# A change to a kernel

A Trainium2 kernel in raw Bass. Each change is traced through the code before it is run; then its result is given, and at the end why.

## The inputs

From the reference program:

~~~python
D_MODEL = 1024
BATCH = 1
SEQ = 256
DEPTH = 2
N_META = 16
Q_BLOCK = 128
ROPE_THETA = 500000.0
RMS_EPS = 1e-6
MLA_HEADS = 8
MLA_NOPE = 64
MLA_ROPE = 32
MLA_V = 64
MLA_Q_RANK = 384
MLA_KV_RANK = 256
DIFF_HEADS = 4
DIFF_DH = 64
DIFF_ROPE = DIFF_DH // 4
D_FF = -(-(8 * D_MODEL) // (3 * 256)) * 256
COL_Q_LAT = MLA_Q_RANK
COL_KV_LAT = MLA_KV_RANK
COL_K_ROPE = MLA_ROPE
COL_DIFF_Q = DIFF_HEADS * 2 * DIFF_DH
COL_DIFF_K = DIFF_HEADS * 2 * DIFF_DH
COL_DIFF_V = DIFF_HEADS * 2 * DIFF_DH
COL_GATE_A = D_MODEL
COL_GATE_B = D_MODEL
IN_COLS = COL_Q_LAT + COL_KV_LAT + COL_K_ROPE + COL_DIFF_Q + COL_DIFF_K + COL_DIFF_V + COL_GATE_A + COL_GATE_B
kernel_name = "hybrid_mla_diffattn_gated_block"
_drawn_inputs = setup_inputs
def setup_inputs(seed: int = 0) -> dict:
    key = jax.random.key(seed)
    ks = jax.random.split(key, 20)
    f32 = jnp.float32
    def w(k, shape, fan_in):
        return jax.random.normal(k, shape, f32) * (fan_in ** -0.5)
    def gain(k, shape):
        return 1.0 + 0.02 * jax.random.normal(k, shape, f32)
    return {
        "x": jax.random.normal(ks[0], (BATCH, SEQ, D_MODEL), f32),
        "meta_tokens": jax.random.normal(ks[1], (N_META, D_MODEL), f32),
        "norm_mix_pre": gain(ks[2], (DEPTH, D_MODEL)),
        "norm_mix_post": gain(ks[3], (DEPTH, D_MODEL)),
        "norm_ffn_pre": gain(ks[4], (DEPTH, D_MODEL)),
        "norm_ffn_post": gain(ks[5], (DEPTH, D_MODEL)),
        "w_in": w(ks[6], (DEPTH, D_MODEL, IN_COLS), D_MODEL),
        "mla_q_norm": gain(ks[7], (DEPTH, MLA_Q_RANK)),
        "mla_kv_norm": gain(ks[8], (DEPTH, MLA_KV_RANK)),
        "mla_w_uq": w(ks[9], (DEPTH, MLA_Q_RANK, MLA_HEADS * (MLA_NOPE + MLA_ROPE)), MLA_Q_RANK),
        "mla_w_ukv": w(ks[10], (DEPTH, MLA_KV_RANK, MLA_HEADS * (MLA_NOPE + MLA_V)), MLA_KV_RANK),
        "w_o_mla": w(ks[11], (DEPTH, MLA_HEADS * MLA_V, D_MODEL), MLA_HEADS * MLA_V),
        "diff_lambda": 0.1 * jax.random.normal(ks[12], (DEPTH, 4, DIFF_DH), f32),
        "diff_subln": gain(ks[13], (DEPTH, 2 * DIFF_DH)),
        "w_o_diff": w(ks[14], (DEPTH, DIFF_HEADS * 2 * DIFF_DH, D_MODEL), DIFF_HEADS * 2 * DIFF_DH),
        "w_out": w(ks[15], (DEPTH, D_MODEL, D_MODEL), D_MODEL),
        "w_gate_up": w(ks[16], (DEPTH, D_MODEL, 2 * D_FF), D_MODEL),
        "w_down": w(ks[17], (DEPTH, D_FF, D_MODEL), D_FF),
    }
def setup_inputs(seed=0):
    import zlib
    import numpy as np
    out = dict(_drawn_inputs(seed))
    spreads = {}
    factors = {'norm_ffn_post': 3.379,
     'mla_q_norm': 8.0,
     'mla_kv_norm': 7.302,
     'diff_lambda': 8.0,
     'diff_subln': 7.788}
    for name, (base, spread) in spreads.items():
        noise = np.random.default_rng([zlib.crc32(name.encode()), seed]).standard_normal(out[name].shape)
        drawn = base * np.exp(spread * noise) if base else spread * noise
        out[name] = __import__('jax').numpy.asarray(drawn.astype(out[name].dtype))
    for name, factor in factors.items():
        out[name] = (out[name] * factor).astype(out[name].dtype)
    return out
~~~

## The kernel

This version passes the check below. Parts that the changes do not touch are left out, as marked.

~~~python
import concourse.bass as bass
from concourse import mybir
from contextlib import ExitStack
import math
import numpy as np
P = 128
D_MODEL, SEQ, DEPTH, N_META = 1024, 256, 2, 16
TOK = SEQ + N_META
MLA_HEADS, NOPE, ROPE, MLA_V = 8, 64, 32, 64
Q_RANK, KV_RANK = 384, 256
DIFF_HEADS, DIFF_DH = 4, 64
DIFF_ROPE = DIFF_DH // 4
D_FF = -(-(8 * D_MODEL) // (3 * 256)) * 256
THETA, EPS = 500000.0, 1e-6
MLA_SCALE = 1.0 / math.sqrt(NOPE + ROPE)
DIFF_SCALE = 1.0 / math.sqrt(DIFF_DH)
LAM_INIT = [0.8 - 0.6 * math.exp(-0.3 * l) for l in range(DEPTH)]
MASKED = -1e30
KC = D_MODEL // P
QC, KVC = Q_RANK // P, KV_RANK // P
FC = D_FF // P
HW = NOPE + ROPE
DOWN_SPLIT = (6, 6, 5, 5)
SLOT = 8 * P
RING, RAW, AHEAD, BANKS = 8, 4, 6, 4
HI_AHEAD = AHEAD + 1
CH = [(0, 16), (16, 144), (144, 272)]
KEYS = [(0, 128), (128, 256), (256, 272)]
B0, B1, A0, A1 = 0, 272, 272, 416
HEAD_SUMS = 448
UNITS = DIFF_HEADS + MLA_HEADS
MAPS = 2 * DIFF_HEADS + MLA_HEADS
def first_map(u):
    return 2 * u if u < DIFF_HEADS else u + DIFF_HEADS
def token_chunks(t0):
    return [c for c in CH if c[0] >= t0]
NORMS = 7
PRE_MIX, NQ, NKV, NDIFF, POST_MIX, PRE_FFN, POST_FFN = range(NORMS)
PE_ADDS = {PRE_MIX, POST_MIX, PRE_FFN, POST_FFN}
LAST_NORM = NORMS * DEPTH - 1
CHUNKS = {PRE_MIX: KC, NQ: QC, NKV: KVC, POST_MIX: KC, PRE_FFN: KC, POST_FFN: KC}
ENDS = {"lat": [1] * 6, "dq": [1] * 4, "dk": [1] * 4, "dv": [1] * 4, "uq": [2, 2, 2], "ukv": [4, 4],
        "gate": [1] * 16, "oa": [2] * 4, "ob": [2] * 4, "out": [1] * 8, "gu": [1] * (2 * FC),
        "down": [0, 0, 0, 1] * KC}
TURNS = [("uq", 0), ("dv", 0), ("uq", 1), ("dv", 1), ("uq", 2), ("dv", 2), ("ukv", 0), ("dv", 3), ("ukv", 1)]
O_DQ = Q_RANK + KV_RANK + ROPE
O_DK = O_DQ + DIFF_HEADS * 2 * DIFF_DH
O_DV = O_DK + DIFF_HEADS * 2 * DIFF_DH
O_G = O_DV + DIFF_HEADS * 2 * DIFF_DH
G_MIXPRE, G_MIXPOST, G_FFNPRE, G_FFNPOST, G_Q, G_KV, G_SUB = 0, 8, 16, 24, 32, 35, 37
GAINS = 38
C_ID, C_MASK, C_MASKM, C_COSD, C_SIND, C_COSM, C_SINM = 0, 128, 256, 512, 784, 1056, 1328
C_ALL = 1600
class Plan:
    def __init__(self):
# ... lines 56 to 75 left out
        for l in range(DEPTH):
            for k in range(NORMS):
                if k in CHUNKS:
                    K = l * NORMS + k
# ... lines 80 to 87 left out
def build_trunk(nc: bass.Bass, xT, weights, gains, lam_in, consts, outT):
    f32, f32r, bf16 = mybir.dt.float32, mybir.dt.float32r, mybir.dt.bfloat16
    ALU, ACT, AX = mybir.AluOpType, mybir.ActivationFunctionType, mybir.AxisListType
    plan = Plan()
    ctx = ExitStack()
    with ctx:
        base = -(-nc.sbuf_base // 32) * 32
        def place(at, tensors):
            made = []
            for name, shape, dt in tensors:
                size = int(np.prod(shape[1:])) * (2 if dt == bf16 else 4)
                made.append(nc.alloc_sbuf_tensor_at(name, shape, dt, offset=at))
                at += -(-size // 32) * 32
            return made, at
# ... lines 102 to 115 left out
        (q_t, dqk, v_tok, gates), at = place(att0, [
            ("q_t", [P, MLA_HEADS, TOK], f32), ("dqk_t", [P, 8, TOK], f32),
            ("v_tok", [P, 3, 1024], f32), ("gates", [P, 16, TOK], f32)])
# ... lines 119 to 142 left out
        ident = cst[:, 0:P]
        cos_d, sin_d, cos_m, sin_m = (cst[:, P + TOK * i:P + TOK * (i + 1)] for i in range(4))
        stage = y[:, 0:2, 0:256]
        eps = small[:, 0:1]
# ... lines 147 to 150 left out
        rec = [small[:, 32 + 12 * i:44 + 12 * i] for i in range(2)]
# ... lines 152 to 156 left out
        idle_act = small[:, 91:92]
        gsub = small[:, 88:90]
        lam_raw = b_t.rearrange("p a b -> p (a b)")[:, 0:4 * DEPTH * DIFF_DH]
        ps = [ctx.enter_context(nc.psum_tensor(f"bank{i}", [P, 512], f32)) for i in range(8)]
        def sem(name):
            return ctx.enter_context(nc.semaphore(name))
# ... lines 163 to 168 left out
        pe_done, tile_free = sem("pe_done"), sem("tile_free")
        dve_step = sem("dve_step")
        warm_ready, const_ready, lam_ready, lam_exp = sem("warm_ready"), sem("const_ready"), sem("lam_ready"), sem("lam_exp")
        sq_ready, sq_added = sem("sq_ready"), sem("sq_added")
        norm_sum, norm_std, norm_rec, norm_bc, norm_ready = (sem(n) for n in ("norm_sum", "norm_std", "norm_rec", "norm_bc", "norm_ready"))
        r_ready, h_hi, h_lo = sem("r_ready"), sem("h_hi_ready"), sem("h_lo_ready")
        lat_ready_hi, lat_ready_lo = sem("lat_hi_ready"), sem("lat_lo_ready")
        rope_in, rope_done, kr_ready, k_copied, q_placed = (sem(n) for n in ("rope_in", "rope_done", "kr_ready", "k_copied", "q_placed"))
        v_ready, v_copied = sem("v_ready"), sem("v_copied")
        meta_half, meta_scores, meta_shift, meta_exp, meta_probs, meta_pt, meta_copied = (sem(n) for n in ("meta_half", "meta_scores", "meta_shift", "meta_exp", "meta_probs", "meta_pt", "meta_copied"))
        scores_ready, negmax_ready, exp_ready, probs_ready = (sem(n) for n in ("scores_ready", "negmax_ready", "exp_ready", "probs_ready"))
        pt_ready, pt_copied, pv_ready, out_hi, out_copied = (sem(n) for n in ("pt_ready", "pt_copied", "pv_ready", "out_hi", "out_copied"))
        od_squared, od_ready, od_hi_ready, od_lo_ready = sem("od_squared"), sem("od_ready"), sem("od_hi_ready"), sem("od_lo_ready")
        sig_ready, mix_ready, mix_hi, mix_lo = sem("sig_ready"), sem("mix_ready"), sem("mix_hi"), sem("mix_lo")
        silu_done, ff_prod, ff_hi_ready, ff_lo_ready = sem("silu_done"), sem("ff_prod"), sem("ff_hi_ready"), sem("ff_lo_ready")
        block = ctx.enter_context(nc.Block())
        def T0(l):
            return 0 if l < DEPTH - 1 else N_META
        def boundary_from(b):
            return N_META if b >= 2 * DEPTH - 1 else 0
        @block.sync
        def _(sp):
            def load(n, width, i=None, per=0):
                m = n if i is None else n + per * i
                if n >= RAW:
                    sp.wait_ge(lo_ready, m - RAW + 1)
                src = weights[bass.ds(m * P, P), 0:width] if i is not None else weights[m * P:(m + 1) * P, 0:width]
                sp.dma_start(w_raw[:, n % RAW, 0:width], src).then_inc(raw_in[n % RAW], 16)
            xc = xT.rearrange("p (k t) -> p k t", k=KC)
            sp.dma_start(gain[:, :, :], gains.rearrange("p (l g) -> p l g", l=DEPTH)).then_inc(gain_in, 16)
            two = weights[0:2 * P, :].rearrange("(s p) c -> p s c", s=2)
            for q in range(4):
                sp.dma_start(r[:, 2 * q:2 * q + 2, :], xc[:, 2 * q:2 * q + 2, :]).then_inc(x_in[q], 16)
                if q in (0, 2):
                    at = q * SLOT // 4
                    sp.dma_start(w_raw[:, 0:2, at:at + SLOT // 2], two[:, :, at:at + SLOT // 2]).then_inc(half_in[q // 2], 16)
            sp.dma_start(cst[:, 0:P], consts[:, 0:P]).then_inc(id_in, 16)
            load(2, SLOT)
            load(3, SLOT)
            load(4, SLOT)
            sp.dma_start(cst[:, P:], consts[:, 512:C_ALL]).then_inc(tables_in, 16)
            load(5, SLOT)
            sp.dma_start(stage, consts[:, P:512 + P].rearrange("p (a b) -> p a b", a=2)[:, :, 0:256]).then_inc(mask_in, 16)
            sp.dma_start(lam_raw, lam_in).then_inc(mask_in, 16)
            first = 6
            for l in range(DEPTH):
                d0 = plan.slot[l, "down", 0]
                whole = (d0 - first) // RING
                with sp.Fori(0, whole) as i:
                    for j in range(RING):
                        load(first + j, SLOT, i, RING)
                for n in range(first + whole * RING, d0):
                    load(n, SLOT)
                with sp.Fori(0, KC // 2) as i:
                    for j in range(RING):
                        load(d0 + j, DOWN_SPLIT[j % 4] * P, i, RING)
                first = d0 + 4 * KC
            out = outT.rearrange("p (k t) -> p k t", k=KC)
            for c in range(0, KC, 2):
                sp.wait_ge(r_ready, KC * (2 * DEPTH - 1) + c // 2 + 1)
                sp.dma_start(out[:, c:c + 2, :], r[:, c:c + 2, N_META:TOK]).then_inc(out_done, 16)
            sp.wait_ge(out_done, 16 * KC // 2)
        @block.scalar
        def _(act):
            def split(n, i=None, per=0):
                if n >= plan.slots:
                    return
                u, v = (0, 0) if i is None else (per * i, 4 * per * i)
                act.wait_ge(raw_in[n % RAW], 16 * (n // RAW + (n % RAW >= 2)) + v)
                if n >= RING:
                    act.wait_ge(pe_done, plan.slot_done[n - RING] + u)
                act.activation(w_hi[:, n % RING, :], w_raw[:, n % RAW, :], ACT.Copy).then_inc(hi_ready, 1)
            def square(K, c, src, t0):
                if c == 0:
                    if K >= 2:
                        act.wait_ge(norm_sum, K - 1)
                    dst = acc[:, K % 2, t0:]
                else:
                    if plan.sq_free[K, c]:
                        how, value = plan.sq_free[K, c]
                        act.wait_ge(sq_added if how == "add" else norm_sum, value)
                    dst = sq[:, plan.sq_place[K, c], t0:]
                act.activation(dst, src, ACT.Square).then_inc(sq_ready, 1)
            def root(K, bank, width, t0, heads=1, col=0):
                act.wait_ge(norm_sum, K + 1)
                if K >= 2:
                    act.wait_ge(norm_rec, K - 1)
                n = heads * len(token_chunks(t0))
                act.activation(std[K % 2][:, 0:n], ps[bank][:, col:col + n], ACT.Sqrt, bias=eps, scale=1.0 / width).then_inc(norm_std, 1)
            def boundary(b, K, g, l):
                t0 = boundary_from(b)
                for c in range(KC):
                    act.wait_ge(r_ready, KC * (b - 1) + c + 1)
                    act.activation(hh[:, c, t0:], r[:, c, t0:], ACT.Copy, scale=gain[:, l, g + c:g + c + 1]).then_inc(h_hi, 1)
                    square(K, c, r[:, c, t0:], t0)
            act.wait_ge(const_ready, 1)
            act.activation(idle_act, eps, ACT.Sqrt)
            act.wait_ge(gain_in, 16)
            def first_hi(*chunks):
                for c in chunks:
                    act.wait_ge(x_in[c // 2], 16)
                    act.activation(hh[:, c, :], r[:, c, :], ACT.Copy, scale=gain[:, 0, G_MIXPRE + c:G_MIXPRE + c + 1]).then_inc(h_hi, 1)
            def quarter_split(q):
                act.wait_ge(half_in[q // 2], 16)
                cols = slice(q * SLOT // 4, (q + 1) * SLOT // 4)
                act.activation(w_hi[:, 0:2, cols], w_raw[:, 0:2, cols], ACT.Copy).then_inc(hi_ready if q == 3 else quarter_hi, 2 if q == 3 else 1)
            def first_squares(*chunks):
                for c in chunks:
                    square(0, c, r[:, c, :], 0)
# ... lines 278 to 291 left out
            for l in range(DEPTH):
                t0, K0 = T0(l), NORMS * l
                S = lambda name, i=0: plan.slot[l, name, i]
                TL = lambda name, i=0: plan.tile[l, name, i]
# ... lines 296 to 333 left out
                def v_evac(g):
                    act.wait_ge(v_ready, 3 * l + g + 1)
                    for c, (a, b) in enumerate(KEYS):
                        n = b - a
                        if g == 0:
                            act.activation(v_tok[0:n, c, 0:512], ps[4 + c][0:n, :], ACT.Copy).then_inc(v_copied, 1)
                        else:
                            act.activation(v_tok[0:n, c, 512 + 256 * (g - 1):768 + 256 * (g - 1)], ps[4 + c][0:n, 0:256], ACT.Copy).then_inc(v_copied, 1)
                def exps(u):
                    maps = [(4, 0, 0), (5, 1, 2)] if u < DIFF_HEADS else [(4 + u % 2, u % 2, 0)]
                    scale = DIFF_SCALE if u < DIFF_HEADS else MLA_SCALE
                    for m, (bank, e, s) in enumerate(maps):
                        act.wait_ge(negmax_ready, MAPS * l + first_map(u) + m + 1)
                        for part, (a, b) in enumerate(((B0, B1), (A0, A1))):
                            last = act.activation(e_t[:, e, a:b], ps[bank][:, a:b], ACT.Exp, bias=mx[u % 2][:, s + part:s + part + 1],
                                                  scale=scale, accum_out=sm[u % 2][:, s + part:s + part + 1])
                        last.then_inc(exp_ready, 1)
                def hi_out(u):
                    if u < DIFF_HEADS:
                        return
                    h = u - DIFF_HEADS
                    o = 64 * (h % 2)
                    act.wait_ge(pv_ready, UNITS * l + u + 1)
                    act.activation(am_hi[o:o + 64, h // 2, t0:], ps[7][o:o + 64, t0:TOK], ACT.Copy).then_inc(out_hi, 1)
                def pt_evac(u):
                    act.wait_ge(pt_ready, UNITS * l + u + 1)
                    b = u % 2
                    act.activation(pt_edge[:, b, :], ps[6][0:16, 384:416], ACT.Copy)
                    act.activation(pt[:, b, :], ps[6][:, 0:384], ACT.Copy).then_inc(pt_copied, 1)
                for i in range(16):
                    u = i - 4
# ... lines 365 to 371 left out
                            act.activation(pm[:, 1, 128:256], pm[:, 0, 128:256], ACT.Exp, scale=DIFF_SCALE).then_inc(meta_exp, 1)
                        continue
                    exps(u)
                    if u >= 1:
                        hi_out(u - 1)
                    split(S("gate") + i + HI_AHEAD)
                    if u == 0 and l == 0:
                        act.wait_ge(meta_pt, 1)
                        act.activation(ptm[:, :, :], ps[7][0:16, 256:256 + 16 * UNITS].rearrange("p (a b) -> p a b", a=UNITS), ACT.Copy).then_inc(meta_copied, 1)
                    pt_evac(u)
                    if u == 5:
                        act.wait_ge(out_copied, UNITS * l + 4)
                        act.activation(b_t[:, :, t0:], od[:, :, t0:], ACT.Square).then_inc(od_squared, 1)
                hi_out(UNITS - 1)
                K = K0 + NDIFF
                root(K, 6, 2 * DIFF_DH, t0, DIFF_HEADS, HEAD_SUMS)
                for half in range(2):
                    act.wait_ge(tile_free, TL("gate") + 8 * half + 8)
                    act.activation(gates[:, 8 * half:8 * half + 8, t0:], gates[:, 8 * half:8 * half + 8, t0:], ACT.Sigmoid).then_inc(sig_ready, 1)
                    split(S("oa") + half + HI_AHEAD)
                for i in range(2, 4):
                    split(S("oa") + i + HI_AHEAD)
                    for d in range(2 * i - 4, 2 * i - 2):
                        act.wait_ge(od_ready, DIFF_HEADS * l + d + 1)
                        act.activation(od_hi[:, d, t0:], od[:, d, t0:], ACT.Copy, scale=gsub[:, l:l + 1]).then_inc(od_hi_ready, 1)
                def square_tile(K, t, m):
                    if m == KC - 2:
                        act.activation(idle_act, eps, ACT.Sqrt)
                    if m < KC - 1 and K != LAST_NORM:
                        act.wait_ge(tile_free, t + 1)
                        square(K, m, y[:, m, t0:], t0)
                    else:
                        act.wait_ge(pe_done, plan.tile_done[t])
                        square(K, m, ps[t % BANKS][:, t0:TOK], t0)
                def mix_split(m):
                    act.wait_ge(mix_ready, KC * l + m + 1)
                    act.activation(hh[:, m, t0:], gates[:, 8 + m, t0:], ACT.Copy).then_inc(mix_hi, 1)
                for i in range(4):
                    split(S("ob") + i + HI_AHEAD)
# ... lines 411 to 418 left out
                def pair(j, i=None, first=False):
# ... lines 420 to 423 left out
                    J = FC * l + j
                    split(s + HI_AHEAD, i, per)
                    if not first:
                        hi_ff(j - 1, i)
                    act.wait_ge(tile_free, t + 1 + o)
                    if J >= 2:
                        act.wait_ge(ff_prod, J - 1 + p)
                    act.activation(sbuf_[:, j % 2, t0:], gbuf[:, j % 2, t0:], ACT.Silu).then_inc(silu_done, 1)
                    split(s + 1 + HI_AHEAD, i, per)
                def hi_ff(j, i=None):
                    p = 0 if i is None else 4 * i
                    act.wait_ge(ff_prod, FC * l + j + 1 + p)
                    dst = ff_hi[:, j, t0:] if i is None else ff_hi[:, bass.ds(4 * i + j, 1), t0:]
                    src = pbuf[:, j % 2, t0:] if i is None else pbuf[:, j % 2:j % 2 + 1, t0:]
                    act.activation(dst, src, ACT.Copy).then_inc(ff_hi_ready, 1)
                pair(0, first=True)
                pair(1)
# ... lines 441 to 443 left out
                hi_ff(21)
                TD, SD = TL("down"), S("down")
                for m in range(KC):
                    for j in range(4):
                        split(SD + 4 * m + j + HI_AHEAD)
                    square_tile(K0 + POST_FFN, TD + m, m)
                root(K0 + POST_FFN, 7, D_MODEL, t0)
                if l < DEPTH - 1:
                    boundary(2 * l + 2, K0 + NORMS + PRE_MIX, G_MIXPRE, l + 1)
        @block.gpsimd
        def _(pool):
            def sum_squares(K, t0):
                for c in range(1, CHUNKS[K % NORMS] - (K % NORMS in PE_ADDS)):
                    pool.wait_ge(sq_ready, plan.sq0[K] + c + 1)
                    if c > 1:
                        pool.wait_ge(sq_added, plan.add0[K] + c - 1)
                    pool.tensor_tensor(acc[:, K % 2, t0:], acc[:, K % 2, t0:], sq[:, plan.sq_place[K, c], t0:], ALU.add).then_inc(sq_added, 1)
            def rope_add(l, i, dst, src):
                if i == 0:
                    pool.wait_ge(sq_added, plan.add0[NORMS * l + NKV] + KVC - 1)
                else:
                    pool.wait_ge(rope_done, 4 * l + i)
                pool.wait_ge(rope_in, 4 * l + i + 1)
                pool.tensor_tensor(dst, dst, src, ALU.add).then_inc(rope_done, 1)
            sum_squares(0, 0)
            for l in range(DEPTH):
                t0, K0 = T0(l), NORMS * l
                sum_squares(K0 + NQ, t0)
                sum_squares(K0 + NKV, 0)
                rope_add(l, 0, krope[64:96, :], b_t[64:96, 0, :])
                rope_add(l, 1, dqk[:, 0:4, t0:], rot["dq"][:, :, t0:])
                rope_add(l, 2, dqk[:, 4:8, :], rot["dk"])
                rope_add(l, 3, q_rot[:, :, t0:], rot["uq"][:, :, t0:])
                pool.wait_ge(rope_done, 4 * (l + 1))
                for m in range(KC):
                    pool.wait_ge(tile_free, plan.tile[l, "ob", m] + 1)
                    pool.tensor_tensor(gates[:, 8 + m, t0:], gates[:, 8 + m, t0:], gates[:, m, t0:], ALU.add).then_inc(mix_ready, 1)
                sum_squares(K0 + POST_MIX, t0)
                sum_squares(K0 + PRE_FFN, t0)
                def product(j, i=None):
                    o = 0 if i is None else RING * i
                    p = 0 if i is None else 4 * i
                    J = FC * l + j
                    pool.wait_ge(silu_done, J + 1 + p)
                    pool.wait_ge(tile_free, plan.tile[l, "gu", 0] + 2 * j + 2 + o)
                    if J >= 2:
                        pool.wait_ge(ff_lo_ready, J - 1 + p)
                    pool.tensor_tensor(pbuf[:, j % 2, t0:], sbuf_[:, j % 2, t0:], ubuf[:, j % 2, t0:], ALU.mult).then_inc(ff_prod, 1)
                product(0)
                product(1)
                with pool.Fori(0, 5) as i:
                    for j in range(2, 6):
                        product(j, i)
                sum_squares(K0 + POST_FFN, t0)
                if l < DEPTH - 1:
                    sum_squares(K0 + NORMS + PRE_MIX, 0)
        @block.vector
        def _(dve):
            steps = [0]
            def step(ins):
                steps[0] += 1
                ins.then_inc(dve_step, 1)
                return steps[0]
            def after(v):
                dve.wait_ge(dve_step, v)
            def split(n, i=None, per=0):
                if n >= plan.slots:
                    return
                u = 0 if i is None else per * i
                dve.wait_ge(hi_ready, n + 1 + u)
                dve.tensor_tensor(w_lo[:, n % RING, :], w_raw[:, n % RAW, :], w_hi[:, n % RING, :].bitcast(f32),
                                  ALU.subtract).then_inc(lo_ready, 1)
            def recip(K, t0, heads=1):
                n = heads * len(token_chunks(t0))
                dve.wait_ge(norm_std, K + 1)
                if K >= 2:
                    dve.wait_ge(norm_bc, K - 1)
                dve.reciprocal(rec[K % 2][:, 0:n], std[K % 2][:, 0:n]).then_inc(norm_rec, 1)
            def take(K, bank, dst, t0):
                dve.wait_ge(norm_bc, K + 1)
                dve.tensor_copy(dst[:, t0:], ps[bank][:, 64 + t0:64 + TOK]).then_inc(norm_ready, 1)
            def evac(t, dst, factor, rows=slice(0, P), t0=0):
                dve.wait_ge(pe_done, plan.tile_done[t])
                dve.tensor_tensor(dst, ps[t % BANKS][rows, t0:TOK], factor, ALU.mult).then_inc(tile_free, 1)
            def lo_part(b, c, g, l, t0):
                dve.wait_ge(h_hi, KC * b + c + 1)
                dve.scalar_tensor_tensor(out=hl[:, c, t0:], in0=r[:, c, t0:], scalar=gain[:, l, g + c:g + c + 1],
                                         in1=hh[:, c, t0:].bitcast(f32), op0=ALU.mult, op1=ALU.subtract).then_inc(h_lo, 1)
            def residual(b, K, gp, lp, t0):
                for c in range(KC):
                    if c:
                        dve.wait_ge(r_ready, KC * (b - 1) + c)
                    ins = dve.scalar_tensor_tensor(out=tres[:, t0:], in0=y[:, c, t0:], scalar=gain[:, lp, gp + c:gp + c + 1],
                                                   in1=ps[7][:, 64 + t0:64 + TOK], op0=ALU.mult, op1=ALU.mult)
                    if c < KC - 1:
                        after(step(ins))
                    else:
                        ins.then_inc(norm_ready, 1)
                        dve.wait_ge(norm_ready, K + 1)
                    dve.tensor_tensor(r[:, c, t0:], r[:, c, t0:], tres[:, t0:], ALU.add).then_inc(r_ready, 1)
                    if c:
                        lo_part(b, c - 1, *nxt(b), t0)
                lo_part(b, KC - 1, *nxt(b), t0)
            def nxt(b):
                return (G_FFNPRE, b // 2) if b % 2 else (G_MIXPRE, b // 2)
# ... lines 549 to 552 left out
            def quarter_split(q):
                dve.wait_ge(hi_ready if q == 3 else quarter_hi, 2 if q == 3 else q + 1)
                cols = slice(q * SLOT // 4, (q + 1) * SLOT // 4)
                dve.tensor_tensor(w_lo[:, 0:2, cols], w_raw[:, 0:2, cols], w_hi[:, 0:2, cols].bitcast(f32),
                                  ALU.subtract).then_inc(lo_ready if q == 3 else quarter_lo, 2 if q == 3 else 1)
# ... lines 558 to 568 left out
            def lambda_sums():
                dve.wait_ge(id_in, 16)
                dve.wait_ge(mask_in, 32)
                dve.tensor_copy(identb[:, :], ident)
                dve.tensor_copy(maskb[:, :], stage[:, 0, 0:P])
                dve.tensor_copy(maskmb[:, 0:128], stage[0:16, 0, 128:256])
                dve.tensor_copy(maskmb[:, 128:256], stage[0:16, 1, 0:128]).then_inc(const_ready, 1)
                pairs = lam_raw.rearrange("p (a two d) -> p a two d", a=2 * DEPTH, two=2)
                prod = tres[:, 0:256].rearrange("p (a d) -> p a d", a=2 * DEPTH)
                after(step(dve.tensor_tensor(prod, pairs[:, :, 0, :], pairs[:, :, 1, :], ALU.mult)))
                dve.reduce_sum(lamp, prod, AX.X).then_inc(lam_ready, 1)
            def lambdas():
                dve.wait_ge(lam_exp, 1)
                for l in range(DEPTH):
                    v = step(dve.tensor_tensor(neglam[:, l:l + 1], lam_e[:, 2 * l + 1:2 * l + 2], lam_e[:, 2 * l:2 * l + 1], ALU.subtract))
                    after(v)
                    step(dve.tensor_scalar(neglam[:, l:l + 1], neglam[:, l:l + 1], LAM_INIT[l], None, ALU.subtract))
                    step(dve.tensor_scalar(gsub[:, l:l + 1], gain[:, l, G_SUB:G_SUB + 1], 1.0 - LAM_INIT[l], None, ALU.mult))
                after(steps[0])
                dve.memset(idle, 0.0).then_inc(const_ready, 1)
            for l in range(DEPTH):
                t0, K0 = T0(l), NORMS * l
                S = lambda name, i=0: plan.slot[l, name, i]
                TL = lambda name, i=0: plan.tile[l, name, i]
# ... lines 593 to 597 left out
                def rotary_factors():
                    for dst, tab in ((rc_d, cos_d), (rs_d, sin_d)):
                        step(dve.tensor_tensor(dst[:, :], rstd_h[:, :], tab, ALU.mult))
                    for dst, tab in ((rc_q, cos_m), (rs_q, sin_m)):
                        v = step(dve.tensor_tensor(dst[64:96, :], rstd_h[64:96, :], tab[64:96, :], ALU.mult))
                    after(v)
                for i in range(5):
                    c0 = t0 if i < QC else 0
                    if i >= 2 or l:
                        K = K0 + NQ if i < QC else K0 + NKV
# ... lines 608 to 681 left out
                def gate(i):
                    evac(TL("gate") + i, gates[:, i, t0:], rstd_h[:, t0:], t0=t0)
                def unit_maps(u):
                    return [(4, 0, 0), (5, 1, 2)] if u < DIFF_HEADS else [(4 + u % 2, u % 2, 0)]
                def negmax(u):
                    U = UNITS * l + u
                    if U >= 2:
                        dve.wait_ge(probs_ready, U - 1)
                    scale = DIFF_SCALE if u < DIFF_HEADS else MLA_SCALE
                    for m, (bank, e, s) in enumerate(unit_maps(u)):
                        dve.wait_ge(scores_ready, MAPS * l + first_map(u) + m + 1)
                        dve.reduce_max(mx[u % 2][:, s:s + 1], ps[bank][:, B0:B1], AX.X)
                        v = step(dve.reduce_max(mx[u % 2][:, s + 1:s + 2], ps[bank][:, A0:A1], AX.X))
                        after(v)
                        dve.tensor_scalar(mx[u % 2][:, s:s + 2], mx[u % 2][:, s:s + 2], -scale, None, ALU.mult).then_inc(negmax_ready, 1)
                def probs(u):
                    M = MAPS * l + first_map(u)
# ... lines 699 to 718 left out
                def out_part(u):
                    if u < DIFF_HEADS:
                        dve.wait_ge(pv_ready, UNITS * l + u + 1)
                        dve.tensor_copy(od[:, u, t0:], ps[7][:, t0:TOK]).then_inc(out_copied, 1)
                    else:
                        h = u - DIFF_HEADS
                        o = 64 * (h % 2)
                        dve.wait_ge(out_hi, MLA_HEADS * l + h + 1)
                        dve.tensor_tensor(am_lo[o:o + 64, h // 2, t0:], ps[7][o:o + 64, t0:TOK], am_hi[o:o + 64, h // 2, t0:].bitcast(f32),
                                          ALU.subtract).then_inc(out_copied, 1)
                for i in range(16):
                    u = i - 4
                    if u < 0:
                        split(S("gate") + i + AHEAD)
                        if i == 3 and l == 0:
# ... lines 734 to 747 left out
                            after(v)
                            dve.tensor_tensor(pm[:, 2, 128:192], pm[:, 2, 128:192], pm[:, 2, 192:256], ALU.add).then_inc(meta_probs, 1)
                        if i == 3:
                            negmax(0)
# ... lines 752 to 754 left out
                        negmax(u)
                    probs(u)
                    if u >= 1:
                        out_part(u - 1)
                    split(S("gate") + i + AHEAD)
                    gate(i)
                out_part(UNITS - 1)
                K = K0 + NDIFF
                recip(K, t0, DIFF_HEADS)
                dve.wait_ge(sig_ready, 2 * l + 1)
                for m in range(KC):
                    evac(TL("oa") + m, gates[:, m, t0:], gates[:, m, t0:], t0=t0)
                    if m == 2:
                        dve.wait_ge(norm_bc, K + 1)
                        for d in range(DIFF_HEADS):
                            dve.tensor_tensor(od[:, d, t0:], ps[4 + d][:, 64 + t0:64 + TOK], od[:, d, t0:], ALU.mult).then_inc(od_ready, 1)
                    if m in (4, 5):
                        for d in (2 * m - 8, 2 * m - 7):
                            dve.wait_ge(od_hi_ready, DIFF_HEADS * l + d + 1)
                            dve.scalar_tensor_tensor(out=od_lo[:, d, t0:], in0=od[:, d, t0:], scalar=gsub[:, l:l + 1],
                                                     in1=od_hi[:, d, t0:].bitcast(f32), op0=ALU.mult, op1=ALU.subtract).then_inc(od_lo_ready, 1)
                    if m % 2:
                        split(S("oa") + m // 2 + AHEAD)
                dve.memset(idle, 0.0).then_inc(norm_ready, 1)
                def mix_low(m):
                    dve.wait_ge(mix_hi, KC * l + m + 1)
                    dve.tensor_tensor(hl[:, m, t0:], gates[:, 8 + m, t0:], hh[:, m, t0:].bitcast(f32), ALU.subtract).then_inc(mix_lo, 1)
                dve.wait_ge(sig_ready, 2 * l + 2)
                for m in range(KC):
                    if m % 2 == 0:
                        split(S("ob") + m // 2 + AHEAD)
                    evac(TL("ob") + m, gates[:, 8 + m, t0:], gates[:, 8 + m, t0:], t0=t0)
                    if m >= 2:
                        mix_low(m - 2)
                mix_low(KC - 2)
                mix_low(KC - 1)
                def to_y(K, t, m):
                    if m < KC - 1 and K != LAST_NORM:
                        dve.wait_ge(pe_done, plan.tile_done[t])
                    else:
                        dve.wait_ge(sq_ready, plan.sq0[K] + m + 1)
                    if K == LAST_NORM:
                        dve.tensor_scalar(y[:, m, t0:], ps[t % BANKS][:, t0:TOK], gain[:, l, G_FFNPOST + m:G_FFNPOST + m + 1], None,
                                          ALU.mult).then_inc(tile_free, 1)
                    else:
                        dve.tensor_copy(y[:, m, t0:], ps[t % BANKS][:, t0:TOK]).then_inc(tile_free, 1)
                for m in range(KC):
                    split(S("out") + m + AHEAD)
                    to_y(K0 + POST_MIX, TL("out") + m, m)
                recip(K0 + POST_MIX, t0)
                dve.wait_ge(norm_bc, K0 + POST_MIX + 1)
                residual(2 * l + 1, K0 + POST_MIX, G_MIXPOST, l, t0)
                split(S("gu") + AHEAD)
# ... lines 808 to 810 left out
                def pair(j, i=None, first=False):
# ... lines 812 to 814 left out
                    J = FC * l + j
                    if not first:
                        split(s + AHEAD, i, RING)
                    for k, buf in ((0, gbuf), (1, ubuf)):
                        dve.wait_ge(pe_done, plan.tile_done[t + k] + o)
                        if J >= 2:
                            dve.wait_ge(ff_prod if k else silu_done, J - 1 + p)
                        dve.tensor_tensor(buf[:, j % 2, t0:], ps[(t + k) % BANKS][:, t0:TOK], rstd_h[:, t0:], ALU.mult).then_inc(tile_free, 1)
                        if k == 0:
                            split(s + 1 + AHEAD, i, RING)
                    if not first:
                        lo_ff(j - 1, i)
                def lo_ff(j, i=None):
                    p = 0 if i is None else 4 * i
                    dve.wait_ge(ff_hi_ready, FC * l + j + 1 + p)
                    at_j = slice(j, j + 1) if i is None else bass.ds(4 * i + j, 1)
                    dve.tensor_tensor(ff_lo[:, at_j, t0:], pbuf[:, j % 2:j % 2 + 1, t0:], ff_hi[:, at_j, t0:].bitcast(f32),
                                      ALU.subtract).then_inc(ff_lo_ready, 1)
# ... lines 833 to 838 left out
                for m in range(KC):
                    for j in range(4):
                        split(S("down") + 4 * m + j + AHEAD)
                    to_y(K0 + POST_FFN, TL("down") + m, m)
                recip(K0 + POST_FFN, t0)
                dve.wait_ge(norm_bc, K0 + POST_FFN + 1)
                if l < DEPTH - 1:
                    residual(2 * l + 2, K0 + POST_FFN, G_FFNPOST, l, t0)
            rstd2 = ps[7][:, None, 64 + N_META:64 + TOK].to_broadcast([P, 2, SEQ])
            for c in range(0, KC, 2):
                after(step(dve.tensor_tensor(y[:, c:c + 2, N_META:], y[:, c:c + 2, N_META:], rstd2, ALU.mult)))
                dve.tensor_tensor(r[:, c:c + 2, N_META:], r[:, c:c + 2, N_META:], y[:, c:c + 2, N_META:], ALU.add).then_inc(r_ready, 1)
        @block.tensor
        def _(pe):
            def slot_ready(n, i=None):
                pe.wait_ge(lo_ready, n + 1 + (0 if i is None else RING * i))
            def bank_free(t, i=None, per=0):
                if t >= BANKS:
                    pe.wait_ge(tile_free, t - BANKS + 1 + (0 if i is None else per * i))
            def block(t, n, at, width, hi, lo, t0, first, last):
                dst = ps[t % BANKS][0:width, t0:TOK]
                wh, wl = (w[:, n % RING, at:at + width] for w in (w_hi, w_lo))
                pe.matmul(dst, wh, hi, start=first, stop=False)
                pe.matmul(dst, wh, lo, start=False, stop=False)
                return pe.matmul(dst, wl, hi, start=False, stop=last)
            def tile(t, n, at, width, src, t0, i=None, per=0, inside=None):
                bank_free(t, i, per)
                for k, (a, b) in enumerate(src):
                    if inside and k in inside:
                        inside[k]()
                    mm = block(t, n, at + k * width, width, a, b, t0, k == 0, k == len(src) - 1)
                mm.then_inc(pe_done, 1)
            def first_tiles(tiles, ready, before=None, spread_factors=None):
                if tiles[0][1]:
# ... lines 873 to 875 left out
                for k in range(KC):
# ... lines 877 to 886 left out
                    for t, n, src, t0 in tiles:
                        mm = pe.matmul(ps[t % BANKS][:, t0:TOK], w_hi[:, n % RING, k * P:(k + 1) * P], src[k][1],
                                       start=False, stop=k == KC - 1)
                        if k == KC - 1:
                            mm.then_inc(pe_done, 1)
            def sums(a, bank, col, srcs, count=True, last_ready=None):
                chunks = token_chunks(a)
                for s, src in enumerate(srcs):
                    if s:
                        last_ready()
                    for c, (t_a, _) in enumerate(chunks):
                        last = s == len(srcs) - 1 and c == len(chunks) - 1
                        mm = pe.matmul(ps[bank][:, col + c:col + c + 1], src[:, t_a:t_a + P], ones, start=s == 0 and c == 0, stop=last)
                if count:
                    mm.then_inc(norm_sum, 1)
            def norm_sums(K, bank, t0):
                k = K % NORMS
                pe.wait_ge(sq_added, plan.add0[K] + CHUNKS[k] - 1 - (k in PE_ADDS))
                before = K - 1 if k == NKV else K
                if before > 0:
                    pe.wait_ge(norm_ready, before)
                parts = [acc[:, K % 2, :]] + ([sq[:, plan.sq_place[K, CHUNKS[k] - 1], :]] if k in PE_ADDS else [])
                sums(t0, bank, 0, parts, last_ready=lambda: pe.wait_ge(sq_ready, plan.sq0[K] + CHUNKS[k]))
            def spread(K, bank, t0, col=0, count=True):
                for c, (a, b) in enumerate(token_chunks(t0)):
                    n = b - a
                    mm = pe.matmul(ps[bank][:, 64 + a:64 + b], rec[K % 2][0:n, col + c:col + c + 1].to_broadcast([n, P]),
                                   ident[0:n, 0:n], start=True, stop=True)
                if count:
                    mm.then_inc(norm_bc, 1)
            def keep_clock(n):
                for _ in range(n):
                    pe.matmul(ps[6][:, 0:P], identb[:, :], identb[:, :], start=True, stop=True)
            def post_norm(K):
                norm_sums(K, 7, t0)
                keep_clock(10)
                norm_spread(K, 7, t0)
                keep_clock(28)
            def norm_spread(K, bank, t0):
                pe.wait_ge(norm_rec, K + 1)
                spread(K, bank, t0)
            pe.wait_ge(warm_ready, 1)
            keep_clock(50)
            for l in range(DEPTH):
                t0, K0 = T0(l), NORMS * l
                S = lambda name, i=0: plan.slot[l, name, i]
                TL = lambda name, i=0: plan.tile[l, name, i]
# ... lines 934 to 952 left out
                def latent_spreads():
                    norm_spread(K0 + NQ, 7, t0)
                    norm_spread(K0 + NKV, 6, 0)
# ... lines 956 to 990 left out
                def qk(u, a, b):
                    if u < DIFF_HEADS:
                        return [(dqk[o:o + 64, u, a:b], dqk[o:o + 64, 4 + u, :]) for o in (0, 64)]
                    h = u - DIFF_HEADS
                    return [(q_t[0:96, h, a:b], k_t[0:96, h, :])]
                def keys_ready():
                    pe.wait_ge(rope_done, 4 * (l + 1))
                    pe.wait_ge(q_placed, 4 * (l + 1))
                    pe.wait_ge(kr_ready, l + 1)
                    pe.wait_ge(k_copied, MLA_HEADS * (l + 1))
                def meta_rows():
                    pe.matmul(ps[7][0:16, 0:256], identb[0:16, 0:16], maskmb[:, :], start=True, stop=False)
                    maps = [(q, k) for u_ in range(4, 12) for q, k in qk(u_, 0, 16)]
                    maps += [qk(u_, 0, 16)[s] for s in range(2) for u_ in range(4)]
                    for m, (q, k) in enumerate(maps):
                        mm = pe.matmul(ps[7][0:16, 16 * m:16 * m + 16], q, k[:, 0:16], start=False, stop=m == 15)
                        if m == 11:
                            mm.then_inc(meta_half, 1)
                            pe.wait_ge(meta_half, 1)
                    mm.then_inc(meta_scores, 1)
                def meta_transposes():
                    pe.wait_ge(meta_probs, 1)
                    for u in range(UNITS):
                        m = 8 + u if u < DIFF_HEADS else u - DIFF_HEADS
                        mm = pe.matmul(ps[7][0:16, 256 + 16 * u:272 + 16 * u], pm[:, 2, 16 * m:16 * m + 16], ident[0:16, 0:16],
                                       start=True, stop=True)
                    mm.then_inc(meta_pt, 1)
                def scores(u):
                    U = UNITS * l + u
                    if U:
                        pe.wait_ge(exp_ready, MAPS * l + first_map(u))
                    for m, (q_a, k) in enumerate(qk(u, 16, 144)):
                        q_b = qk(u, 144, 272)[m][0]
                        bank = ps[4 + m] if u < DIFF_HEADS else ps[4 + u % 2]
                        pe.matmul(bank[:, B0:B1], q_b, k, start=True, stop=False)
                        pe.matmul(bank[:, A0:A1], q_a, k[:, 0:144], start=False, stop=False)
                        diagonals = bank[:, 144:432].rearrange("p (a b) -> p a b", a=2)[:, :, 0:P]
                        pe.matmul(diagonals, identb[:, :], maskb[:, None, :].to_broadcast([P, 2, P]), start=False, stop=True).then_inc(scores_ready, 1)
                def head_sums(d):
                    pe.wait_ge(od_squared, l + 1)
                    sums(t0, 6, HEAD_SUMS + len(token_chunks(t0)) * d, [b_t[:, d, :]], d == DIFF_HEADS - 1)
                def first_scores():
                    pe.wait_ge(v_copied, 9 * (l + 1))
                    scores(0)
                def transposes(u):
                    pe.wait_ge(probs_ready, UNITS * l + u + 1)
                    e = e_t[:, 0 if u < DIFF_HEADS else u % 2, :]
                    for col, src in ((0, A0), (128, B0), (256, B0 + 128)):
                        pe.transpose(ps[6][:, col:col + P], e[:, src:src + P], ident)
                    for col, src in ((384, A0 + 128), (400, B0 + 256)):
                        mm = pe.matmul(ps[6][0:16, col:col + 16], e[:, src:src + 16], ident[:, P - 16:P], start=True, stop=True)
                    mm.then_inc(pt_ready, 1)
                def pv(u):
                    U = UNITS * l + u
# ... lines 1045 to 1073 left out
                    tile(TL("gate") + i, S("gate") + i, 0, P, late, t0, inside=inside)
# ... lines 1075 to 1083 left out
                K = K0 + NDIFF
                def two_half_tiles(st, src, chunk_ready):
                    slot_ready(S(st))
                    bank_free(TL(st) + 1)
                    for k in range(4):
                        chunk_ready(k)
                        for m in range(2):
                            mm = block(TL(st) + m, S(st), (m * 4 + k) * P, P, *src[k], t0, k == 0, k == 3)
                            if k == 3:
                                mm.then_inc(pe_done, 1)
                src = [(am_hi[:, k, t0:], am_lo[:, k, t0:]) for k in range(4)]
                def heads_ready(k):
                    if k == 1:
                        pv(UNITS - 1)
                    pe.wait_ge(out_copied, UNITS * l + DIFF_HEADS + 2 * (k + 1))
                two_half_tiles("oa", src, heads_ready)
# ... lines 1100 to 1102 left out
                    tile(TL("oa") + m, S("oa") + m // 2, (m % 2) * 4 * P, P, src, t0)
# ... lines 1104 to 1144 left out
def rope_table(rot, rows, period):
    half = rot // 2
    inv = (np.float32(THETA) ** (-np.arange(0, rot, 2, dtype=np.float32) / np.float32(rot))).astype(np.float32)
    ang = (np.arange(TOK, dtype=np.float32)[:, None] * inv[None, :]).astype(np.float32)
    c, s = np.cos(ang).T.astype(np.float32), np.sin(ang).T.astype(np.float32)
    cos, sin = np.ones((P, TOK), np.float32), np.zeros((P, TOK), np.float32)
    for p0 in range(rows, P, period):
        cos[p0:p0 + half], cos[p0 + half:p0 + rot] = c, c
        sin[p0:p0 + half], sin[p0 + half:p0 + rot] = s, -s
    return cos, sin
def constants():
    c = np.zeros((P, C_ALL), np.float32)
    c[:, C_ID:C_ID + P] = np.eye(P)
    c[:, C_MASK:C_MASK + P] = np.where(np.arange(P)[None, :] > np.arange(P)[:, None], MASKED, 0.0)
    m16 = np.where(np.arange(16)[None, :] > np.arange(16)[:, None], MASKED, 0.0)
    for m in range(16):
        c[0:16, C_MASKM + 16 * m:C_MASKM + 16 * m + 16] = m16
    c[:, C_COSD:C_COSD + TOK], c[:, C_SIND:C_SIND + TOK] = rope_table(DIFF_ROPE, 0, DIFF_DH)
    c[:, C_COSM:C_COSM + TOK], c[:, C_SINM:C_SINM + TOK] = rope_table(ROPE, 0, ROPE)
    return c
def pack_weights(w_in, w_uq, w_ukv, w_oa, w_ob, w_out, w_gu, w_down):
    plan = Plan()
    packed = np.zeros((plan.slots, P, SLOT), np.float32)
    def blocks(w, k0, k1, c0, width):
        a = w[k0 * P:k1 * P, c0:c0 + width]
        return a.reshape(k1 - k0, P, width).transpose(1, 0, 2).reshape(P, (k1 - k0) * width)
    def put(n, parts):
        at = 0
        for a in parts:
            packed[n, :, at:at + a.shape[1]] = a
            at += a.shape[1]
    for l in range(DEPTH):
        S = lambda name, i=0: plan.slot[l, name, i]
# ... lines 1178 to 1206 left out
def kernel(x, meta_tokens, norm_mix_pre, norm_mix_post, norm_ffn_pre, norm_ffn_post, w_in, mla_q_norm,
# ... lines 1208 to 1210 left out
    A = lambda a: np.asarray(a)
# ... lines 1212 to 1222 left out
    ins = [nc.dram_tensor(k, v.shape, f32, kind="ExternalInput").ap() for k, v in arrays.items()]
    out = nc.dram_tensor("out_t", (P, KC * SEQ), f32, kind="ExternalOutput").ap()
# ... lines 1225 to 1229 left out
~~~

## The check

Each version is built for the chip and then run in the instruction-level simulator with its race detector on. The run must end, and the outputs must be finite and agree with the reference within bounds. A version can fail by a data race, a semaphore race, a deadlock, NaN or inf, wrong values, a read of memory that it has not written, or a refusal by the build. The simulator fills memory that was never written with NaN and refuses most reads of bytes that still belong to an earlier tile. The race detector takes semaphore waits and drains, with what follows from them, as order. Queue order serves between TensorE's matmuls and transposes, except in the row-tile case below; on another engine it does not order a compute instruction's write after an earlier compute instruction's read, whatever the distance. It also counts as data races, when nothing orders them, two engines on one PSUM bank and 32-partition quadrant, reads included; two matmuls from different row tiles of one tiling mode into one bank and quadrant; and two Pool instructions in which different Q7 cores both read or both write the same 16 partitions, the cores being counted from each operand's start partition. A wait on an engine's compute instruction covers its earlier compute instructions. Most reads of SBUF or PSUM bytes last written under another tensor's name are refused, padding included.

## Change 1, to the kernel above

~~~diff
--- before.py
+++ after.py
@@ -180,6 +180,7 @@
         pt_ready, pt_copied, pv_ready, out_hi, out_copied = (sem(n) for n in ("pt_ready", "pt_copied", "pv_ready", "out_hi", "out_copied"))
         od_squared, od_ready, od_hi_ready, od_lo_ready = sem("od_squared"), sem("od_ready"), sem("od_hi_ready"), sem("od_lo_ready")
         sig_ready, mix_ready, mix_hi, mix_lo = sem("sig_ready"), sem("mix_ready"), sem("mix_hi"), sem("mix_lo")
+        last_factor, last_scaled, last_pair = sem("last_factor"), sem("last_scaled"), sem("last_pair")
         silu_done, ff_prod, ff_hi_ready, ff_lo_ready = sem("silu_done"), sem("ff_prod"), sem("ff_hi_ready"), sem("ff_lo_ready")
         block = ctx.enter_context(nc.Block())
         def T0(l):
@@ -224,8 +225,11 @@
                         load(d0 + j, DOWN_SPLIT[j % 4] * P, i, RING)
                 first = d0 + 4 * KC
             out = outT.rearrange("p (k t) -> p k t", k=KC)
-            for c in range(0, KC, 2):
-                sp.wait_ge(r_ready, KC * (2 * DEPTH - 1) + c // 2 + 1)
+            for c in (0, 2, KC - 2, 4):
+                if c == KC - 2:
+                    sp.wait_ge(last_pair, 1)
+                else:
+                    sp.wait_ge(r_ready, KC * (2 * DEPTH - 1) + c // 2 + 1)
                 sp.dma_start(out[:, c:c + 2, :], r[:, c:c + 2, N_META:TOK]).then_inc(out_done, 16)
             sp.wait_ge(out_done, 16 * KC // 2)
         @block.scalar
@@ -450,6 +454,8 @@
                 root(K0 + POST_FFN, 7, D_MODEL, t0)
                 if l < DEPTH - 1:
                     boundary(2 * l + 2, K0 + NORMS + PRE_MIX, G_MIXPRE, l + 1)
+            act.wait_ge(norm_bc, LAST_NORM + 1)
+            act.activation(rstd_h[:, N_META:], ps[7][:, 64 + N_META:64 + TOK], ACT.Copy).then_inc(last_factor, 1)
         @block.gpsimd
         def _(pool):
             def sum_squares(K, t0):
@@ -497,6 +503,12 @@
                 sum_squares(K0 + POST_FFN, t0)
                 if l < DEPTH - 1:
                     sum_squares(K0 + NORMS + PRE_MIX, 0)
+            pool.wait_ge(last_factor, 1)
+            pool.wait_ge(tile_free, plan.tile[DEPTH - 1, "down", KC - 1] + 1)
+            c, late = KC - 2, slice(N_META, TOK)
+            pool.tensor_tensor(y[:, c:, late], y[:, c:, late], rstd_h[:, None, late].to_broadcast([P, 2, SEQ]), ALU.mult).then_inc(last_scaled, 1)
+            pool.wait_ge(last_scaled, 1)
+            pool.tensor_tensor(r[:, c:, late], r[:, c:, late], y[:, c:, late], ALU.add).then_inc(last_pair, 1)
         @block.vector
         def _(dve):
             steps = [0]
@@ -845,7 +857,7 @@
                 if l < DEPTH - 1:
                     residual(2 * l + 2, K0 + POST_FFN, G_FFNPOST, l, t0)
             rstd2 = ps[7][:, None, 64 + N_META:64 + TOK].to_broadcast([P, 2, SEQ])
-            for c in range(0, KC, 2):
+            for c in range(0, KC - 2, 2):
                 after(step(dve.tensor_tensor(y[:, c:c + 2, N_META:], y[:, c:c + 2, N_META:], rstd2, ALU.mult)))
                 dve.tensor_tensor(r[:, c:c + 2, N_META:], r[:, c:c + 2, N_META:], y[:, c:c + 2, N_META:], ALU.add).then_inc(r_ready, 1)
         @block.tensor
~~~

### Trace

1. Hunks in order.
   - Semaphores: adds `last_factor`, `last_scaled`, `last_pair`.
   - sync: the output DMAs go in the order c = 0, 2, 6, 4. c = 6 waits on `last_pair`, the others on `r_ready`.
   - scalar tail: waits `norm_bc >= LAST_NORM + 1`, then copies `ps[7][:, 80:336]` to `rstd_h[:, 16:272]` and increments `last_factor`.
   - gpsimd tail: two `tensor_tensor` on `y[:, 6:8, 16:272]` and `r[:, 6:8, 16:272]`, with `last_scaled` between them and `last_pair` after.
   - vector tail: the final loop becomes c = 0, 2, 4.

2. Semaphore arithmetic. KC = 8 and DEPTH = 2, so `r_ready` stands at 8·3 = 24 after the three residual boundaries (b = 1, 2, 3, eight increments each). The shortened vector loop adds three, ending at 27. The sync waits are c = 0: 25, c = 2: 26, c = 4: 24 + 2 + 1 = 27. All are reachable, and 27 is the last value produced. `last_pair` is incremented once and waited at 1. `out_done` gets 4 × 16 = 64, and the final wait is 16·8//2 = 64. These counts close.

3. Can the order 0, 2, 6, 4 hang? The sync queue stalls at c = 6 until Pool finishes. Pool needs `last_factor` from ScalarE and `tile_free` for the last down tile. ScalarE needs `norm_bc` 14 (NORMS·DEPTH = 14, LAST_NORM = 13), the same value that the vector code waits on through `dve.wait_ge(norm_bc, K0 + POST_FFN + 1)`, with 7 + 6 + 1 = 14. Nothing there waits on the output DMAs, so there is no cycle. Each new semaphore has one producing instruction and one waiting engine, so no wait can be met by a different increment.

4. Pool operands. Both instructions touch SBUF only: `y`, `r` and `rstd_h`. The factor reaches Pool through the ScalarE copy rather than from `ps[7]`, which respects the Trainium skill's PSUM page, where GpSimd has no PSUM access. Shapes are [128, 2, 256] for all operands; `rstd_h[:, None, late]` is broadcast over the middle dimension with step 0. The partitions come from dim 0. Legal.

5. Are the bytes of `y[:, 6:8]` written before Pool reads them? `to_y` writes `y[:, m, t0:]` with `t0 = T0(1) = 16`, and each write increments `tile_free`. Pool waits for the increment of tile ("down", 7), and a wait covers that engine's earlier instructions, so m = 6 and m = 7 have both landed. For LAST_NORM, `square_tile` reads the PSUM tile rather than `y`, so ScalarE does not read these chunks. The vector loop now stops at c = 4, touching chunks 0 to 5, disjoint from Pool's 6 and 7.

6. Pool read-after-write: the first product writes `y[:, 6:8]` and the second instruction reads it. `pool.wait_ge(last_scaled, 1)` lies between them, so both the read and the repeated use of the partitions are ordered. `r[:, 6:8]` was last written by the boundary-3 residual and read by `lo_part`. Those vector instructions precede the vector's last `tile_free` increment, on which Pool waits. The DMA of c = 6 waits on `last_pair`. Closed.

7. `rstd_h` as destination: who still reads it? The printed vector readers in this layer are `gate` and the `pair` products of the gate-up phase. ScalarE's write waits on `norm_bc` 14, which follows `norm_rec` 14 through `norm_spread`, and that follows the vector's `recip` for norm 13. The earlier vector reads are therefore covered. The allocation of `rstd_h` is among lines left out, so whether it shares bytes with another tensor is not decidable. The copy itself writes columns 16 to 271, exactly those that Pool reads under that name.

8. Now the PSUM source of that copy. The spread of norm 13 writes `ps[7][:, 64 + a:64 + b]` for the chunks from t0 = 16, which gives columns 80 to 335. Both readers use these columns, after `norm_bc` 14, so the values are there. Who else touches bank 7 at that time?
   - ScalarE: `act.activation(rstd_h[:, N_META:], ps[7][:, 64 + N_META:64 + TOK], ACT.Copy)`, released by `act.wait_ge(norm_bc, LAST_NORM + 1)`, value 14.
   - VectorE: `rstd2 = ps[7][:, None, 64 + N_META:64 + TOK]` is an operand of the `tensor_tensor` on `y` in each trip, released by `dve.wait_ge(norm_bc, K0 + POST_FFN + 1)`, value 14.

9. Is there an edge between those two engines? Run the vector tail: c = 0 reads bank 7 over 128 partitions, `after(step(...))` waits on its own `dve_step`, then the add increments `r_ready`. c = 2 and c = 4 repeat this. None waits on `last_factor`, whose only waiter is Pool. ScalarE's tail waits on `norm_bc` alone, not on `r_ready` or `dve_step`. So the ScalarE read is unordered with all three VectorE reads, and one release from TensorE makes the first pair start about together.

10. Could both being reads make it harmless? The Trainium skill's PSUM page says that ScalarE and VectorE on the same bank and 32-partition quadrant collide even when both read, with a hardware error and mostly wrong data. The check counts such an unordered pair as a data race, reads included. Both accesses span all four quadrants of bank 7. Elsewhere the printed code orders such pairs: `to_y` for LAST_NORM waits on `sq_ready` after ScalarE's square of the same tile, and `exps` waits on `negmax_ready` before reading the score bank that VectorE reduced. The new copy has no comparable wait in either direction.

11. Does an omitted line close this? The ScalarE tail, the VectorE tail and both waits are printed in full. `norm_bc` is incremented by TensorE's `spread`, and no common predecessor orders its two successors. The TensorE lines after the spread are partly left out; `post_norm`, where it makes the spread, follows it with `keep_clock(28)` on bank 6, another bank. No TensorE line can order the two tails either, because neither waits on anything further.

12. Weighing. The counts, Pool operands, `y`, `r` and output DMAs close. What remains is the unordered ScalarE and VectorE pair on bank 7 after `norm_bc` 14, present on every schedule because no semaphore links them. The values that each would compute are otherwise right, and nothing hangs. The forecast is a data race on the PSUM bank.

Verdict before the run: it fails with a data race (chance of passing: 4 in 100).

### Result

The version failed with a data race.

~~~text
PsumBankConflict: PSUM bank conflict (core 0): Activation READ(bank7) and the earlier DVE READ(bank7) both use PSUM bank 7, partitions 0-31, and nothing orders them: the earlier instruction is DVE instruction #1000 and engine Activation is only synchronized with DVE instructions through #999.
Prior Instruction I-4165 : DVE TensorTensor wait:S[norm_bc]>=14 out=[dt.float32@y_55_set+16:[[2176, 128], [272, 2], [1, 256]]] in=[dt.float32@y_55_set+16:[[2176, 128], [272, 2], [1, 256]], dt.float32@bank7_set+80:[[512, 128], [0, 2], [1, 256]]] op=AluOpType.mult  update:S[dve_step]++1
Current Instruction I-1979 : ACT Activation wait:S[norm_bc]>=14 out=[dt.float32@rstd_h_56_set+16:[[272, 128], [1, 256]]] in=[dt.float32@bank7_set+80:[[512, 128], [1, 256]], 0, 1, 0] func=ActivationFunctionType.Copy  update:S[last_factor]++1
~~~

## Trying a fix

Steps 8 to 10 found this: Activation I-1979 and DVE I-4165 (#1000) both read bank7 after `norm_bc` 14, with Activation ordered only through #999. The repair needs one edge; a VectorE wait on `last_factor` supplies it for all three tail products.

~~~diff
--- before.py
+++ after.py
@@ -857,4 +857,5 @@
                 if l < DEPTH - 1:
                     residual(2 * l + 2, K0 + POST_FFN, G_FFNPOST, l, t0)
+            dve.wait_ge(last_factor, 1)
             rstd2 = ps[7][:, None, 64 + N_META:64 + TOK].to_broadcast([P, 2, SEQ])
             for c in range(0, KC - 2, 2):
~~~

ScalarE's copy now completes before VectorE's first tail read of bank 7. The copy needs only `norm_bc` 14, which depends on the earlier `recip`, so no cycle forms, and no count changes. Pool's tail still works on chunks 6 and 7 beside VectorE. The remaining risk is a fault hidden so far, chiefly in the left-out placement of `rstd_h` or `y`; the earlier waits make one unlikely. Chance of passing: 92 in 100.

The patched version passed the check.

The run confirms that one `last_factor` wait on VectorE closes the fault, in the simulator only: the patched version was not run on a chip. It cures the fault and keeps ScalarE's copy, the Pool pair and the output order. VectorE's first tail read no longer starts beside the copy, an overlap that bank 7 does not allow. The code shows another repair, not run: VectorE could take the factor from `rstd_h` after the same wait.

## Why change 1 failed

The rule is stated by the check, and the Trainium skill's PSUM page gives the hardware reason: two engines may not use one PSUM bank and 32-partition quadrant unordered, reads included. Before the change, VectorE was the only reader of bank 7 after the last spread, and that was the protection.

A chip would be harmed if the reads overlapped: the PSUM page reports a collision error and mostly wrong data. This kernel was not run on a chip.

The trace in hindsight. Steps 8 to 10 decided it, and they hold.

Step 7 is false in "The printed vector readers in this layer are `gate` and the `pair` products": `rotary_factors` also reads `rstd_h`, in four multiplies. The conclusion there holds, since those reads precede `recip` for norm 13 on VectorE.

The other numbers recount: `r_ready` 24 then 27, `out_done` 64, `norm_bc` 14, columns 80 to 335.

Step 11 names `post_norm`, which does not serve norm 13: in the last layer, left-out lines call `norm_sums` and `norm_spread` directly, though the verdict does not need this. Step 7 left open whether `rstd_h` shares bytes with another tensor. The patched version keeps the copy into it and passed, so no fault arose there, but its placement remains unshown.

To carry over. When a change adds a ScalarE read of a PSUM bank and 32-partition quadrant that VectorE also reads, look for an order from one reader to the other, by one semaphore or a chain of them; a common wait on the TensorE producer does not order them, and two reads still conflict.
